# A change to a kernel

A Trainium2 kernel in raw Bass. Each change is traced through the code before it is run; then its result is given, and at the end why.

## The inputs

From the reference program:

~~~python
D_MODEL = 1024
BATCH = 1
SEQ = 512
DEPTH = 2
DEC_BATCH = 8
DEC_SEQ = 8
PAST_LEN = 1024
PAGE_SIZE = 128
HEAD_DIM = 64
MIX_WIDTH = D_MODEL
H_A = (MIX_WIDTH // 2) // HEAD_DIM
D_A = H_A * HEAD_DIM
D_B = MIX_WIDTH - D_A
G_B = 8
DG_B = D_B // G_B
H_C = (MIX_WIDTH // 2) // HEAD_DIM
D_C = H_C * HEAD_DIM
D_D = MIX_WIDTH - D_C
CHUNK = 128
QBLOCK = 128
CONV_W = 3
D_FF = 4 * D_MODEL
N_EVEN = (DEPTH + 1) // 2
N_ODD = DEPTH // 2
EPS = 1e-6
FORGET_BIAS = 2.0
EVEN_WIDTHS = (D_A, D_A, D_A, H_A, D_B, D_B)
ODD_WIDTHS = (D_C, D_C, D_C, D_D, D_D, D_D)
kernel_name = "fox_sgu_stickbreak_shortconv_decoder_step"
~~~

The reference program's inputs, by name, type and shape:

~~~text
x_prompt: float32 [1, 512, 1024]
x_sample: float32 [8, 8, 1024]
cache_fox_k: float32 [1, 80, 128, 8, 64]
cache_fox_v: float32 [1, 80, 128, 8, 64]
cache_fox_logf: float32 [1, 80, 128, 8]
cache_sb_k: float32 [1, 80, 128, 8, 64]
cache_sb_v: float32 [1, 80, 128, 8, 64]
state_conv: float32 [1, 8, 2, 512]
page_table: int32 [8, 8]
g_mix: float32 [2, 1024]
g_mlp: float32 [2, 1024]
g_final: float32 [1024]
w_up: float32 [2, 1024, 4096]
w_down: float32 [2, 4096, 1024]
w_in_even: float32 [1, 1024, 2568]
b_forget: float32 [1, 8]
sgu_g: float32 [1, 512]
sgu_b: float32 [1, 512]
w_spatial: float32 [1, 8, 128, 128]
b_spatial: float32 [1, 8, 128]
w_out_even: float32 [1, 1024, 1024]
w_in_odd: float32 [1, 1024, 3072]
conv_w: float32 [1, 3, 512]
w_out_odd: float32 [1, 1024, 1024]
~~~

## The kernel

This version passes the check below. Parts that the changes do not touch are left out, as marked.

~~~python
import concourse.bass as bass
from concourse import mybir
from contextlib import ExitStack
def trunk(nc, x_prompt, x_sample, cache_fox_k, cache_fox_v, cache_fox_logf, cache_sb_k, cache_sb_v, state_conv,
          page_table, g_mix, g_mlp, g_final, w_up, w_down, w_in_even, b_forget, sgu_g, sgu_b, w_spatial,
          b_spatial, w_out_even, w_in_odd, conv_w, w_out_odd,
          y_prompt, y_sample, p_fox_k, p_fox_v, p_fox_logf, p_sb_k, p_sb_v, p_conv,
          s_fox_k, s_fox_v, s_fox_logf, s_sb_k, s_sb_v, s_conv, s_sgu_v):
    F32, F32R, I32, BF16 = mybir.dt.float32, mybir.dt.float32r, mybir.dt.int32, mybir.dt.bfloat16
    ALU, ACT, AX = mybir.AluOpType, mybir.ActivationFunctionType, mybir.AxisListType
    ds = bass.ds
    P = 128
    NP = x_prompt.shape[1]
    NB, NT = x_sample.shape[0], x_sample.shape[1]
    NS = NB * NT
    T = NP + NS
    TH = T // 2
    DM = x_prompt.shape[2]
    KT = DM // P
    TT = NP // P
    NH, HD = cache_fox_k.shape[3], cache_fox_k.shape[4]
    DA = NH * HD
    CT = DA // P
    POOL = cache_fox_k.shape[1]
    PG = page_table.shape[1]
    FG = w_up.shape[2] // DM
    GB = w_spatial.shape[1]
    QS = float(HD) ** -0.5
    EPS = 1e-6
    NEG = -1e30
# ... lines 31 to 41 left out
    with ctx:
        at = [16512]
        def place(name, shape, dt, offset=None):
            n = 2 if dt == BF16 else 4
            for d in shape[1:]:
                n *= d
            if offset is None:
                offset = at[0]
                at[0] += (n + 31) // 32 * 32
            return nc.alloc_sbuf_tensor_at(name, shape, dt, offset=offset)
        X = place("X", [P, KT, T], F32)
        h_addr = at[0]
        HH = place("HH", [P, KT, T], F32R)
        HL = place("HL", [P, KT, T], F32R)
        Y = place("Y", [P, KT, T], F32, h_addr)
        WR = [place(f"WR{i}", [P, KT, P], F32) for i in range(2)]
        WH = [place(f"WH{i}", [P, KT, P], F32R) for i in range(2)]
        WL = [place(f"WL{i}", [P, KT, P], F32R) for i in range(2)]
        r_addr = at[0]
        R = place("R", [P, T], F32)
        SQS = place("SQS", [P, T], F32)
        TMP = place("TMP", [P, 2, T], F32)
        ident = place("ident", [P, P], F32)
        ones = place("ones", [P, P], F32)
        upto = place("upto", [P, P], F32)
        after_addr = at[0]
# ... lines 68 to 80 stand in the diff
        zeros_w = zero_col[:, 0:1].broadcast_to([P, NP])
        ones_w = ones[:, 0:1].broadcast_to([P, PG * P + NS])
        step_rep = place("step_rep", [NT, NB, NT], F32)
        n_vec = 5 * KT + 3 * CT
        vec = place("vec", [P, n_vec], F32)
# ... lines 86 to 90 left out
        head_rep = place("head_rep", [NB * NH, NB // 2, P], F32)
        D_past = place("D_past", [P, PG, NB, NH], F32)
        small = place("small", [P, 96], F32)
# ... lines 94 to 99 stand in the diff
        VN = place("VN", [P, TT + 1, DA], F32)
        v_feat_addr = arena + 2 * CT * T * 4
# ... lines 102 to 104 left out
        vec_rows = place("vec_rows", [n_vec, P], F32, vr_addr + 8192)
# ... lines 106 to 123 left out
        FT = place("FT", [NH, T], F32, wf_addr + 3 * KT * P * 4)
        at[0] = after_kn
        UE = place("UE", [P, CT, 2 + NP], F32)
        SE = place("SE", [P, CT, NB, 2 + NT], F32)
# ... lines 128 to 146 left out
        B = [ctx.enter_context(nc.psum_tensor(f"B{i}", [P, 512], F32)) for i in range(4)]
        B4 = ctx.enter_context(nc.psum_tensor("B4", [P, 512], F32))
        B5 = ctx.enter_context(nc.psum_tensor("B5", [P, 512], F32))
        B6 = ctx.enter_context(nc.psum_tensor("B6", [P, 512], F32))
        B7 = ctx.enter_context(nc.psum_tensor("B7", [P, 512], F32))
        B = B + [B4, B5, B6, B7]
        S = {}
        def sems(*names):
            for n in names:
# ... lines 156 to 170 stand in the diff
            sems(f"v_in{i}")
        sems("mask_rows", "mask_set", "stored_v", "rec", "srec", "ttr_sample")
        for L in range(2):
            sems(f"nat_turned{L}", f"nat_dve{L}", f"nat_act{L}", f"q_block{L}",
# ... lines 175 to 186 stand in the diff
                    body(it * 2 + (g0 + first + u), it * 2 + (i0 + first + u), u, "next")
            if last_plain:
                for u in range(2):
                    i = n - 2 + u
                    body(g0 + i, i0 + i, u, "next" if u == 0 else None)
# ... lines 192 to 199 left out
        G_IN, G_OUT, G_MLP = [G_IN0, G_IN1], [G_OUT0, G_OUT1], [G_MLP0, G_MLP1]
        n_b = [2 * CT, 3 * CT]
# ... lines 202 to 262 left out
        def pb_tile(i):
# ... lines 264 to 267 left out
        def nat_src(kind, c, i):
            t = {"k": PA[:, CT + c, :], "v": PA[:, 2 * CT + c, :], "g": PB[:, CT + c, :]}[kind]
            return t[:, i * P:min((i + 1) * P, T)]
        def nat_bank(L, n):
            return B[4 + n % 2] if L == 0 and n < NG else B[n % 4]
# ... lines 273 to 289 stand in the diff
                    sp.wait_ge(S["w_low"], g + 1)
                    sp.dma_start(WR[u][:, :, :], view[:, :, ds(i * P + col0, P)]).then_inc(S[f"w_loaded{u}"], 16)
                return body
# ... lines 293 to 302 left out
            for L in range(2):
# ... lines 304 to 334 left out
                unit_loop(sp, load_weights(out_v[L], 2 * P), G_OUT[L] + 2, KT - 2)
                g = G_MLP[L]
                for kind, grp in MLP_ORDER:
# ... lines 338 to 361 stand in the diff
                r = slice(HD * h, HD * h + HD)
                for m, cmp, fill in ((0, ALU.not_equal, 1.0), (1, ALU.is_ge, NEG), (2, ALU.is_gt, NEG)):
                    step(sel(out=mask_f[r, m], in_=mask_f[r, m], compare_op=cmp, fill=fill, base=0, pattern=[[HD, 2], [-1, P]], channel_multiplier=1))
# ... lines 365 to 381 left out
            for L in range(2):
# ... lines 383 to 398 left out
                else:
# ... lines 400 to 402 left out
                    pool.dma_start(p_conv[0, 0], tail_n[0:2, :]).then_inc(S["stored"], 16)
                    pool.dma_start(s_conv[0].rearrange("b r d -> (b r) d"), tail_n[2:2 + 2 * NB, :]).then_inc(S["stored"], 16)
                pool.wait_ge(S[f"nat_dve{L}"], nat_counts(L, "k")[0])
                pool.wait_ge(S[f"nat_act{L}"], nat_counts(L, "k")[1])
                pool.dma_start(tk_p[0, 0].rearrange("(i p) h d -> p i (h d)", p=P), KN[:, 0:TT, :]).then_inc(S["stored_kn"], 16)
                pool.dma_start(tk_s[0].rearrange("b t h d -> (b t) (h d)"), KN[0:NS, TT, :]).then_inc(S["stored_kn"], 16)
                pool.wait_ge(S[f"nat_dve{L}"], nat_counts(L, "v")[0])
# ... lines 410 to 418 stand in the diff
            nc.scalar.preload_act_table_set("natural_log_exp_and_others")
            act.sem_inc(S["evac_act"], 2)
            def cut_high(g):
                act.wait_ge(S[f"w_loaded{g % 2}"], 16 * (g // 2 + 1))
                if g > 1:
                    act.wait_ge(S["unit_done"], g)
                A(WH[g % 2][:], WR[g % 2][:], ACT.Copy).then_inc(S["w_high"], 1)
            def next_high(g, u, more):
                if more == "second":
                    cut_high(g + 2)
                if more != "next":
                    return
                act.wait_ge(S[f"w_loaded{1 - u}"], loads_after(g, u))
                act.wait_ge(S["unit_done"], g + 1)
                A(WH[1 - u][:], WR[1 - u][:], ACT.Copy).then_inc(S["w_high"], 1)
            def loads_after(g, u):
                return (g - u) * 8 + (16 if u == 0 else 32)
# ... lines 436 to 448 stand in the diff
            def evac_up(L, grp):
# ... lines 450 to 479 stand in the diff
            for L in range(2):
                if L == 1:
                    cut_high(G_IN[1] + 1)
                    norm(2)
                def copy_natural(n0, n1):
                    for n in range(n0, n1):
                        if n % 2 == 1:
# ... lines 487 to 489 left out
                            A(nat_dst(kind, i), nat_bank(L, n)[0:rows, :], ACT.Copy).then_inc(S[f"nat_act{L}"], 1)
                unit_loop(act, evac_in(pb_tile), G_IN[L], n_b[L], first_plain=True)
# ... lines 492 to 500 stand in the diff
                    A(LF[:, 2], LF[:, 1], ACT.Exp, scale=-1.0).then_inc(S["f_exp"], 1)
                    act.wait_ge(S["f_exp"], 1)
                    A(LF[:, 1], LF[:, 2], ACT.Ln, bias=1.0).then_inc(S["f_ln"], 1)
# ... lines 504 to 507 left out
                    A(rstd, rstd, ACT.Ln).then_inc(S["ln_scale"], 1)
                    act.wait_ge(S["ln_scale"], 1)
                    A(rstd, rstd, ACT.Exp, scale=-0.5).then_inc(S["ln_scale"], 1)
                    unit_loop(act, evac_in(pa_tile), G_QKV[L] + 2, 3 * CT - 2, i0=2)
# ... lines 512 to 517 stand in the diff
                    if c == 1:
# ... lines 519 to 523 left out
                def copy_ring(*ev):
# ... lines 525 to 530 left out
                    if kind == "new":
                        cols = slice(PG * P, PG * P + NS)
# ... lines 533 to 592 left out
                for s in range(SLOTS + 1):
# ... lines 594 to 612 left out
                    if q == 0 and p >= 2:
# ... lines 614 to 629 stand in the diff
            dve.sem_inc(S["evac_dve"], 2)
            dve.sem_inc(S["w_low"], 2)
            def cut_low(g, u):
                dve.wait_ge(S["w_high"], g + 1)
                V.tensor_tensor(WL[u][:], WR[u][:], WH[u][:].bitcast(F32), ALU.subtract).then_inc(S["w_low"], 1)
            def next_low(g, u, more):
                if more == "second":
# ... lines 637 to 649 stand in the diff
                    for h in range(2):
# ... lines 651 to 666 stand in the diff
                return body
            def norm(z):
                dve.wait_ge(S["rms_sum"], z + 1)
                for h in range(2):
                    last = V.tensor_scalar(R[:, h * TH:(h + 1) * TH], B[h][:, 0:TH], 1.0 / DM, EPS, ALU.mult, ALU.add)
# ... lines 672 to 715 stand in the diff
            for L in range(2):
# ... lines 717 to 723 stand in the diff
                            kind, i = NAT[L][n]
                            dve.wait_ge(S[f"nat_turned{L}"], n + 1)
# ... lines 726 to 731 stand in the diff
                        dve.wait_ge(S["lf_suffix_step"], PG - 1 - j)
# ... lines 733 to 738 stand in the diff
                                    bf[:].unsqueeze(1).broadcast_to([P, TT + 1, NH]), ALU.add).then_inc(S["f_biased"], 1)
                    dve.wait_ge(S["lf_tail"], 1)
                    V.tensor_copy(D_past[:].rearrange("p j b h -> p h b j"),
                                  B7[:, :].rearrange("p (h b j) -> p h b j", h=NH, j=PG)).then_inc(S["d_past"], 1)
                if L == 0:
                    dve.wait_ge(S["f_ln"], 1)
                    V.scalar_tensor_tensor(LF[:, 3], LF[:, 0], 0.0, LF[:, 1], ALU.min, ALU.subtract).then_inc(S["f_logf"], 1)
# ... lines 746 to 803 left out
                    V.tensor_tensor(PB[:, c, :], t, PB[:, c, :], ALU.mult).then_inc(S["sgu_out"], 1)
# ... lines 805 to 845 left out
                    evac_in(pa_tile)(G_QKV[L] + i, i, i % 2, "next")
# ... lines 847 to 971 left out
                for s in range(SLOTS + 1):
# ... lines 973 to 998 left out
# ... lines 999 to 1029 stand in the diff
                                last = M(B[2 * u + h][:, 0:TH], w[u][:, k, :], x[:, k, h * TH:(h + 1) * TH],
# ... lines 1031 to 1036 stand in the diff
                pe.wait_ge(S["evac_dve"], g + 2)
                for m, k in enumerate(order):
                    wait(k)
                    for u in range(2):
                        for n, (w, x) in enumerate(((WH, HH), (WH, HL), (WL, HH))):
                            for h in range(2):
                                last = M(B[2 * u + h][:, 0:TH], w[u][:, k, :], x[:, k, h * TH:(h + 1) * TH],
# ... lines 1044 to 1074 stand in the diff
                            pe.wait_ge(S[f"nat_dve{L}" if n % 2 == 0 else f"nat_act{L}"], (n - apart) // 2 + 1)
                        kind, i = NAT[L][n]
                        for c in range(CT):
                            src = nat_src(kind, c, i)
                            rows = P if i < TT else NS
# ... lines 1080 to 1085 stand in the diff
                    last.then_inc(S["lf_turned"], 1)
# ... lines 1087 to 1316 left out
                def attention_out(k):
                    if k == 0:
                        pe.wait_ge(S[f"o_low{L}"], NTASK)
                        name, count = ring_copied(L, len(RING[L]) - 1)
# ... lines 1321 to 1347 stand in the diff
_OUTS = [(1, 512, 1024), (8, 8, 1024), (1, 1, 512, 8, 64), (1, 1, 512, 8, 64), (1, 1, 512, 8), (1, 1, 512, 8, 64),
# ... lines 1349 to 1366 left out
~~~

## The check

Each version is built for the chip and then run in the instruction-level simulator with its race detector on. The run must end, and the outputs must be finite and agree with the reference within bounds. A version can fail by a data race, a semaphore race, a deadlock, NaN or inf, wrong values, a read of memory that it has not written, or a refusal by the build. The simulator fills memory that was never written with NaN and refuses most reads of bytes that still belong to an earlier tile.

## Change 1, to the kernel above

~~~diff
--- before.py
+++ after.py
@@ -68,13 +68,9 @@
         after = place("after", [P, P], F32)
         seq_upto = place("seq_upto", [P, NB, NT], F32)
         seq_same = place("seq_same", [NS, NB], F32)
-        low_addr = h_addr + KT * T * 4
-        mask_f = place("mask_f", [P, 3, 2, P], F32, low_addr)
         pick_half = place("pick_half", [P, 2, P], BF16)
         neg_late = [place(f"neg_late{i}", [P, 2, P], BF16) for i in range(2)]
         ident_b = place("ident_b", [P, P], BF16)
-        row_rep = place("row_rep", [2 * NT, NH, 2 * NT], F32, low_addr + 4096)
-        row_neg = place("row_neg", [2 * NT, 2, 2, NT], F32, low_addr + 8192)
         late_neg = place("late_neg", [P, 2, NB // 2, NS], BF16)
         stat = place("stat", [P, 32], F32)
         zero_col = place("zero_col", [P, 8], F32)
@@ -94,6 +90,13 @@
         arena = at[0]
         ffH = [place(f"ffH{i}", [P, KT, T], F32R, arena + i * 2 * KT * T * 4) for i in range(2)]
         ffL = [place(f"ffL{i}", [P, KT, T], F32R, arena + (i * 2 + 1) * KT * T * 4) for i in range(2)]
+        h2_addr = arena + 4 * KT * T * 4
+        H2H = place("H2H", [P, KT, T], F32R, h2_addr)
+        H2L = place("H2L", [P, KT, T], F32R, h2_addr + KT * T * 4)
+        low_addr = arena + 24576
+        mask_f = place("mask_f", [P, 3, 2, P], F32, low_addr)
+        row_rep = place("row_rep", [2 * NT, NH, 2 * NT], F32, low_addr + 4096)
+        row_neg = place("row_neg", [2 * NT, 2, 2, NT], F32, low_addr + 8192)
         at[0] = arena
         XN = place("XN", [P, TT + 1, DM], F32, arena)
         PA = place("PA", [P, 3 * CT, T], F32)
@@ -156,15 +159,15 @@
                 S[n] = ctx.enter_context(nc.semaphore(n))
         sems("w_loaded0", "w_loaded1", "w_high", "w_low", "unit_done", "evac_act", "evac_dve",
              "vec_in", "x_in", "small_in", "lfp_in", "sgu_in", "state_in", "pt_in", "wf_in",
-             "consts", "zeroed", "vec_turned", "x_turned", "x_copied", "x_squared", "x_summed",
-             "sum_step", "rms_sum", "rms_mean", "rms_ln", "rms_scale", "normed", "norm_high", "norm_low",
+             "consts", "zeroed", "vec_turned", "x_turned", "x_copied", "x_squared",
+             "sum_step", "rms_sum", "rms_mean", "rms_ln", "rms_scale", "h_high", "h_low", "ident_set", "y_gained", "tok_sum", "tok_mean", "tok_ln", "tok_scale", "y_scaled",
              "lf_turned", "lf_copied", "lf_suffix_step", "lf_suffixed", "lf_tail", "d_past",
              "wf_high", "wf_low", "f_logits", "f_copied", "f_turned", "f_biased", "f_abs", "f_exp", "f_ln", "f_logf", "F_sums",
-             "nbi_set", "relu_squared", "ff_high",
+             "relu_scaled", "relu_squared", "ff_high",
              "ws_turned", "ws_masked", "rep_done", "bd_set", "ln_step", "ln_var", "ln_scale", "ln_done", "mixed", "sgu_step", "sgu_out",
              "sgu_high", "sgu_low", "state_turned", "ue_set", "conv_step", "conv_out", "conv_high", "conv_low",
              "tail_set", "tail_turned", "tail_copied",
-             "y_turned", "y_copied", "stored", "stored_kn")
+             "y_turned", "y_copied", "stored", "stored_kn", "y_stored")
         for i in range(NK):
             sems(f"k_in{i}")
         for i in range(NV):
@@ -175,12 +178,13 @@
                  f"ring{L}", f"scores{L}", f"page_scored{L}", f"av{L}", f"v_used{L}", f"sample_av{L}",
                  f"ring_dve{L}", f"ring_act{L}", f"scores_read{L}", f"probs_raw{L}", f"probs{L}", f"o_high{L}", f"o_low{L}",
                  f"half_read{L}", f"sample_exp{L}", f"sample_probs{L}", f"o_copied{L}", f"os_high{L}", f"scan{L}")
+        H_OF = [(HH, HL), (H2H, H2L)] * 2
         NORM_G = [0, 2 * KT, KT, 3 * KT, 4 * KT]
         CONV_V = 5 * KT
-        def unit_loop(eng, body, g0, n, last_plain=False, first_plain=False, i0=0):
+        def unit_loop(eng, body, g0, n, last_plain=False, first_plain=False, i0=0, ahead=None):
             first = 2 if first_plain else 0
             for u in range(first):
-                body(g0 + u, i0 + u, u, "second" if u == 0 else None)
+                (ahead or body)(g0 + u, i0 + u, u, "second" if u == 0 else None)
             turns = (n - first) // 2 - (1 if last_plain else 0)
             with eng.Fori(0, turns) as it:
                 for u in range(2):
@@ -273,17 +277,20 @@
         def nat_dst(kind, i):
             t = {"k": KN, "v": VN, "g": GN}[kind]
             return t[:, i, :] if i < TT else t[0:NS, i, :]
-        N_STORES = 3 + 2 + 2
+        N_STORES = 3 + 2
         block = ctx.enter_context(nc.Block())
         @block.sync
         def _(sp):
-            sp.dma_start(XN[:, 0:TT, :], x_prompt[0].rearrange("(i p) d -> p i d", p=P)).then_inc(S["x_in"], 16)
-            sp.dma_start(XN[0:NS, TT, :], x_sample.rearrange("b t d -> (b t) d")).then_inc(S["x_in"], 16)
+            for h in range(2):
+                cols = slice(h * DM // 2, (h + 1) * DM // 2)
+                sp.dma_start(XN[:, 0:TT, cols], x_prompt[0].rearrange("(i p) d -> p i d", p=P)[:, :, cols]).then_inc(S["x_in"], 16)
+                sp.dma_start(XN[0:NS, TT, cols], x_sample.rearrange("b t d -> (b t) d")[:, cols]).then_inc(S["x_in"], 16)
+                if h == 0:
+                    sp.dma_start(vec_rows[0:2 * KT, :], g_mix.rearrange("l (k p) -> (l k) p", p=P)).then_inc(S["vec_in"], 16)
+                    sp.dma_start(vec_rows[2 * KT:4 * KT, :], g_mlp.rearrange("l (k p) -> (l k) p", p=P)).then_inc(S["vec_in"], 16)
+                    sp.dma_start(vec_rows[4 * KT:5 * KT, :], g_final.rearrange("(k p) -> k p", p=P)).then_inc(S["vec_in"], 16)
+                    sp.dma_start(vec_rows[5 * KT:n_vec, :], conv_w[0].rearrange("w (k p) -> (w k) p", p=P)).then_inc(S["vec_in"], 16)
             sp.dma_start(pages[0:1, :], page_table.rearrange("(o a) b -> o (a b)", o=1)).then_inc(S["pt_in"], 16)
-            sp.dma_start(vec_rows[0:2 * KT, :], g_mix.rearrange("l (k p) -> (l k) p", p=P)).then_inc(S["vec_in"], 16)
-            sp.dma_start(vec_rows[2 * KT:4 * KT, :], g_mlp.rearrange("l (k p) -> (l k) p", p=P)).then_inc(S["vec_in"], 16)
-            sp.dma_start(vec_rows[4 * KT:5 * KT, :], g_final.rearrange("(k p) -> k p", p=P)).then_inc(S["vec_in"], 16)
-            sp.dma_start(vec_rows[5 * KT:n_vec, :], conv_w[0].rearrange("w (k p) -> (w k) p", p=P)).then_inc(S["vec_in"], 16)
             sp.dma_start(bf[:, :], b_forget[0:1, :].partition_broadcast(P)).then_inc(S["small_in"], 16)
             def load_weights(view, col0):
                 def body(g, i, u, more):
@@ -338,24 +345,34 @@
                     view = up_v[L] if kind == "up" else dn_v[L][grp]
                     unit_loop(sp, load_weights(view, grp * DM if kind == "up" else 0), g, KT)
                     g += KT
+            for i in (TT, 0, 1, 2, 3):
+                if i == TT:
+                    sp.wait_ge(S["y_scaled"], 1)
+                    sp.dma_start(y_sample.rearrange("b t d -> (b t) d"), XN[0:NS, TT, :]).then_inc(S["y_stored"], 16)
+                else:
+                    sp.wait_ge(S["y_scaled"], i + 2)
+                    sp.dma_start(y_prompt[0].rearrange("(i p) d -> p i d", p=P)[:, i, :], XN[:, i, :]).then_inc(S["y_stored"], 16)
+            sp.wait_ge(S["y_stored"], (TT + 1) * 16)
             sp.wait_ge(S["stored"], N_STORES * 16)
             sp.wait_ge(S["stored_kn"], 4 * 16)
             sp.wait_ge(S["stored_v"], 4 * 16)
         @block.gpsimd
         def _(pool):
             g = nc.gpsimd
-            for t in (ident, zero_col, head_rep, step_rep, row_rep, row_neg, mask_f):
+            g.memset(ident[:], 0.0).then_inc(S["zeroed"], 1)
+            pool.wait_ge(S["zeroed"], 1)
+            g.affine_select(out=ident[:], in_=ident[:], compare_op=ALU.not_equal, fill=1.0, base=0, pattern=[[-1, P]], channel_multiplier=1).then_inc(S["ident_set"], 1)
+            for t in (zero_col, head_rep, step_rep, row_rep, row_neg, mask_f):
                 g.memset(t[:], 0.0)
             for t in (ones, upto, after, seq_upto, seq_same):
                 last = g.memset(t[:], 1.0)
             last.then_inc(S["zeroed"], 1)
-            pool.wait_ge(S["zeroed"], 1)
+            pool.wait_ge(S["zeroed"], 2)
             sel = g.affine_select
-            def step(ins, n=[1]):
+            def step(ins, n=[2]):
                 n[0] += 1
                 ins.then_inc(S["zeroed"], 1)
                 pool.wait_ge(S["zeroed"], n[0])
-            sel(out=ident[:], in_=ident[:], compare_op=ALU.not_equal, fill=1.0, base=0, pattern=[[-1, P]], channel_multiplier=1)
             sel(out=upto[:], in_=upto[:], compare_op=ALU.is_ge, fill=0.0, base=0, pattern=[[1, P]], channel_multiplier=-1)
             step(sel(out=after[:], in_=after[:], compare_op=ALU.is_gt, fill=0.0, base=0, pattern=[[-1, P]], channel_multiplier=1))
             for h in range(2):
@@ -410,9 +427,6 @@
                 pool.wait_ge(S[f"nat_act{L}"], nat_counts(L, "v")[1])
                 pool.dma_start(tv_p[0, 0].rearrange("(i p) h d -> p i (h d)", p=P), VN[:, 0:TT, :]).then_inc(S["stored_v"], 16)
                 pool.dma_start(tv_s[0].rearrange("b t h d -> (b t) (h d)"), VN[0:NS, TT, :]).then_inc(S["stored_v"], 16)
-            pool.wait_ge(S["y_copied"], KT)
-            pool.dma_start(y_prompt[0].rearrange("(i p) d -> p i d", p=P), XN[:, 0:TT, :]).then_inc(S["stored"], 16)
-            pool.dma_start(y_sample.rearrange("b t d -> (b t) d"), XN[0:NS, TT, :]).then_inc(S["stored"], 16)
         @block.scalar
         def _(act):
             A = nc.scalar.activation
@@ -436,13 +450,27 @@
             def evac_in(tile_of):
                 def body(g, i, u, more):
                     next_high(g, u, more)
-                    act.wait_ge(S["unit_done"], g + 2)
-                    A(tile_of(i)[:, 0:TH], B[2 * u][:, 0:TH], ACT.Copy).then_inc(S["evac_act"], 1)
+                    act.sem_inc(S["evac_act"], 1)
                 return body
-            def evac_sq(g, i, u, more):
-                next_high(g, u, more)
-                act.wait_ge(S["evac_dve"], g + 3)
-                A(TMP[:, u, :], X[:, ds(i, 1), :], ACT.Square).then_inc(S["evac_act"], 1)
+            def split_high(z, k):
+                gain = vec[:, NORM_G[z] + k:NORM_G[z] + k + 1]
+                if z < 4:
+                    A(H_OF[z][0][:, k, :], X[:, k, :], ACT.Copy, scale=gain).then_inc(S["h_high"], 1)
+                else:
+                    A(Y[:, k, :], X[:, k, :], ACT.Copy, scale=gain).then_inc(S["y_gained"], 1)
+            def evac_sq(z):
+                def body(g, i, u, more):
+                    next_high(g, u, more)
+                    act.wait_ge(S["evac_dve"], g + 3)
+                    split_high(z, i)
+                    A(TMP[:, u, :], X[:, i, :], ACT.Square).then_inc(S["evac_act"], 1)
+                    if z == 4 and i >= 1:
+                        y_natural(i - 1)
+                return body
+            def y_natural(k):
+                act.wait_ge(S["y_turned"], k + 1)
+                A(XN[:, 0:TT, k * P:(k + 1) * P], B[4 + 2 * (k % 2)][:, :].rearrange("p (i c) -> p i c", c=P), ACT.Copy)
+                A(XN[0:NS, TT, k * P:(k + 1) * P], B[5 + 2 * (k % 2)][0:NS, 0:P], ACT.Copy).then_inc(S["y_copied"], 1)
             def evac_none(g, i, u, more):
                 next_high(g, u, more)
                 act.sem_inc(S["evac_act"], 1)
@@ -450,30 +478,28 @@
                 m0 = L * FG * KT + grp * KT
                 def body(g, i, u, more):
                     next_high(g, u, more)
-                    act.wait_ge(S["unit_done"], g + 2)
-                    act.wait_ge(S["evac_dve"], g + 1)
-                    for h in range(2):
-                        last = A(TMP[:, u, h * TH:(h + 1) * TH], B[2 * u + h][:, 0:TH], ACT.Relu)
-                    last.then_inc(S["evac_act"], 1)
+                    act.wait_ge(S["relu_scaled"], i + (m0 + 1))
+                    A(TMP[:, u, :], TMP[:, u, :], ACT.Square).then_inc(S["relu_squared"], 1)
                     act.wait_ge(S["relu_squared"], i + (m0 + 1))
                     A(ffH[grp % 2][:, ds(i, 1), :], TMP[:, u, :], ACT.Copy).then_inc(S["ff_high"], 1)
+                    act.sem_inc(S["evac_act"], 1)
                 return body
             def norm(z):
                 act.wait_ge(S["rms_mean"], z + 1)
                 A(R[:], R[:], ACT.Ln).then_inc(S["rms_ln"], 1)
                 act.wait_ge(S["rms_ln"], z + 1)
                 A(R[:], R[:], ACT.Exp, scale=-0.5).then_inc(S["rms_scale"], 1)
-                for k in range(KT):
-                    act.wait_ge(S["normed"], z * KT + k + 1)
-                    if z < 4:
-                        A(HH[:, k, :], TMP[:, k % 2, :], ACT.Copy).then_inc(S["norm_high"], 1)
+            act.wait_ge(S["vec_turned"], 2)
             for k in range(KT):
-                act.wait_ge(S["x_copied"], k + 1)
+                act.wait_ge(S["x_turned"], k + 1)
+                A(X[:, k, 0:NP], B[2 * (k % 2)][:, :], ACT.Copy).then_inc(S["x_copied"], 1)
+                act.wait_ge(S["x_copied"], 2 * k + 2)
+                split_high(0, k)
                 if k >= 2:
-                    act.wait_ge(S["x_summed"], k - 1)
+                    act.wait_ge(S["sum_step"], k - 1)
                 A(TMP[:, k % 2, :], X[:, k, :], ACT.Square).then_inc(S["x_squared"], 1)
-            cut_high(0)
-            cut_high(1)
+                if k in (0, 1):
+                    cut_high(k)
             norm(0)
             act.wait_ge(S["wf_in"], 16)
             A(WFH[:], WF[:], ACT.Copy).then_inc(S["wf_high"], 1)
@@ -492,9 +518,6 @@
                 if L == 0:
                     act.wait_ge(S["lf_turned"], 1)
                     A(lf_pos[:].rearrange("p h b j -> p (h b j)"), B7[:, :], ACT.Copy).then_inc(S["lf_copied"], 1)
-                    act.wait_ge(S["f_logits"], 1)
-                    A(FT[:, 0:TH], B4[0:NH, 0:TH], ACT.Copy)
-                    A(FT[:, TH:T], B5[0:NH, 0:TH], ACT.Copy).then_inc(S["f_copied"], 1)
                     act.wait_ge(S["f_biased"], 1)
                     A(LF[:, 1], LF[:, 0], ACT.Abs).then_inc(S["f_abs"], 1)
                     act.wait_ge(S["f_abs"], 1)
@@ -512,6 +535,7 @@
                 else:
                     unit_loop(act, evac_in(pa_tile), G_QKV[L], 3 * CT)
                 name = "sgu" if L == 0 else "conv"
+                act.wait_ge(S["unit_done"], G_OUT[L] + 1)
                 for c in range(CT):
                     act.wait_ge(S[f"{name}_out"], c + 1)
                     A(HH[:, CT + c, :], PB[:, c, :], ACT.Copy).then_inc(S[f"{name}_high"], 1)
@@ -614,16 +638,30 @@
                         sample_out_high(p - 2)
                 if L == 1:
                     nc.scalar.preload_act_table_set("natural_log_exp_and_others")
-                unit_loop(act, evac_sq, G_OUT[L], KT, first_plain=True)
+                for i in range(KT):
+                    evac_sq(1 + 2 * L)(G_OUT[L] + i, i, i % 2, "second" if i == 0 else None if i == 1 else "next")
                 cut_high(G_MLP[L] + 1)
                 norm(1 + 2 * L)
                 g = G_MLP[L]
                 for n, (kind, grp) in enumerate(MLP_ORDER):
                     last = L == 1 and n == len(MLP_ORDER) - 1
-                    body = evac_up(L, grp) if kind == "up" else evac_sq if grp == FG - 1 else evac_none
-                    unit_loop(act, body, g, KT, last, n == 0)
+                    if kind == "down" and grp == FG - 1:
+                        for i in range(KT):
+                            evac_sq(2 + 2 * L)(g + i, i, i % 2, None if last and i == KT - 1 else "next")
+                    else:
+                        unit_loop(act, evac_up(L, grp) if kind == "up" else evac_none, g, KT, first_plain=n == 0)
                     g += KT
-            norm(4)
+            y_natural(KT - 1)
+            rt = small[:, 0:TT + 1]
+            act.wait_ge(S["tok_mean"], 1)
+            A(rt, rt, ACT.Ln).then_inc(S["tok_ln"], 1)
+            act.wait_ge(S["tok_ln"], 1)
+            A(rt, rt, ACT.Exp, scale=-0.5).then_inc(S["tok_scale"], 1)
+            act.wait_ge(S["tok_scale"], 1)
+            act.wait_ge(S["y_scaled"], 2)
+            A(XN[:, 1, :], XN[:, 1, :], ACT.Copy, scale=small[:, 1:2]).then_inc(S["y_scaled"], 1)
+            act.wait_ge(S["y_scaled"], 4)
+            A(XN[:, 3, :], XN[:, 3, :], ACT.Copy, scale=small[:, 3:4]).then_inc(S["y_scaled"], 1)
         @block.vector
         def _(dve):
             V = nc.vector
@@ -637,13 +675,20 @@
                     cut_low(g + 2, u)
                 if more == "next":
                     cut_low(g + 1, 1 - u)
-            def evac_in(tile_of):
+            def evac_in(tile_of, b0=0):
                 def body(g, i, u, more):
                     next_low(g, u, more)
                     dve.wait_ge(S["unit_done"], g + 2)
-                    V.tensor_copy(tile_of(i)[:, TH:T], B[2 * u + 1][:, 0:TH]).then_inc(S["evac_dve"], 1)
+                    for h in range(2):
+                        cols = slice(h * TH, (h + 1) * TH)
+                        done = V.tensor_tensor(tile_of(i)[:, cols], B[b0 + 2 * u + h][:, 0:TH], R[:, cols], ALU.mult)
+                    done.then_inc(S["evac_dve"], 1)
                 return body
-            def evac_add(squares):
+            def split_low(z, k):
+                gain = vec[:, NORM_G[z] + k:NORM_G[z] + k + 1]
+                dve.wait_ge(S["h_high"], z * KT + k + 1)
+                V.scalar_tensor_tensor(H_OF[z][1][:, k, :], X[:, k, :], gain, H_OF[z][0][:, k, :].bitcast(F32), ALU.mult, ALU.subtract).then_inc(S["h_low"], 1)
+            def evac_add(z):
                 def body(g, i, u, more):
                     next_low(g, u, more)
                     dve.wait_ge(S["unit_done"], g + 2)
@@ -651,16 +696,21 @@
                         x = X[:, ds(i, 1), h * TH:(h + 1) * TH].rearrange("p o t -> p (o t)")
                         last = V.tensor_tensor(x, B[2 * u + h][:, 0:TH], x, ALU.add)
                     last.then_inc(S["evac_dve"], 1)
-                    if squares:
+                    if z is not None:
+                        if z < 4:
+                            split_low(z, i)
                         dve.wait_ge(S["evac_act"], g + 3)
                         V.tensor_tensor(SQS[:], SQS[:], TMP[:, u, :], ALU.add).then_inc(S["sum_step"], 1)
                 return body
-            def evac_up(L, grp):
+            def evac_up(L, grp, b0=0):
                 m0 = L * FG * KT + grp * KT
                 def body(g, i, u, more):
                     next_low(g, u, more)
-                    dve.wait_ge(S["evac_act"], g + 3)
-                    V.tensor_tensor(TMP[:, u, :], TMP[:, u, :], TMP[:, u, :], ALU.mult).then_inc(S["relu_squared"], 1)
+                    dve.wait_ge(S["unit_done"], g + 2)
+                    for h in range(2):
+                        cols = slice(h * TH, (h + 1) * TH)
+                        done = V.scalar_tensor_tensor(TMP[:, u, cols], B[b0 + 2 * u + h][:, 0:TH], 0.0, R[:, cols], ALU.max, ALU.mult)
+                    done.then_inc(S["relu_scaled"], 1)
                     dve.wait_ge(S["ff_high"], i + (m0 + 1))
                     V.tensor_tensor(ffL[grp % 2][:, ds(i, 1), :], TMP[:, u, :].unsqueeze(1),
                                     ffH[grp % 2][:, ds(i, 1), :].bitcast(F32), ALU.subtract).then_inc(S["evac_dve"], 1)
@@ -672,44 +722,19 @@
                 last.then_inc(S["rms_mean"], 1)
                 V.memset(SQS[:], 0.0)
                 dve.wait_ge(S["rms_scale"], z + 1)
-                def scale(k):
-                    gain = vec[:, NORM_G[z] + k:NORM_G[z] + k + 1]
-                    dst = TMP[:, k % 2, :] if z < 4 else Y[:, k, :]
-                    V.scalar_tensor_tensor(dst, X[:, k, :], gain, R[:], ALU.mult, ALU.mult).then_inc(S["normed"], 1)
-                scale(0)
-                for k in range(KT):
-                    if k + 1 < KT:
-                        if 1 <= k and z < 4:
-                            dve.wait_ge(S["norm_low"], z * KT + k)
-                        scale(k + 1)
-                    if z < 4:
-                        dve.wait_ge(S["norm_high"], z * KT + k + 1)
-                        V.tensor_tensor(HL[:, k, :], TMP[:, k % 2, :], HH[:, k, :].bitcast(F32), ALU.subtract).then_inc(S["norm_low"], 1)
-            dve.wait_ge(S["consts"], 1)
-            V.tensor_copy(pick_half[:], mask_f[:, 0])
-            for m in range(2):
-                V.tensor_copy(neg_late[m][:], mask_f[:, 1 + m])
-            V.tensor_copy(ident_b[:], ident[:])
-            V.memset(late_neg[:], NEG).then_inc(S["mask_set"], 1)
-            dve.wait_ge(S["mask_set"], 1)
             dve.wait_ge(S["vec_turned"], 1)
-            V.tensor_copy(vec[:], B[6][:, 0:n_vec])
-            dve.wait_ge(S["mask_rows"], 1)
-            for p in range(NB // 2):
-                V.tensor_copy(late_neg[:, 0, p, 2 * NT * p:2 * NT * (p + 1)], B[7][:, 0:2 * NT])
-                V.tensor_copy(late_neg[:, 1, p, 2 * NT * p:2 * NT * (p + 1)], B[7][:, 2 * NT:4 * NT]).then_inc(S["mask_set"], 1)
+            V.tensor_copy(vec[:], B[6][:, 0:n_vec]).then_inc(S["vec_turned"], 1)
             for k in range(KT):
                 dve.wait_ge(S["x_turned"], k + 1)
-                V.tensor_copy(X[:, k, 0:NP], B[2 * (k % 2)][:, :])
                 V.tensor_copy(X[:, k, NP:T], B[2 * (k % 2) + 1][:, 0:NS]).then_inc(S["x_copied"], 1)
+                split_low(0, k)
                 dve.wait_ge(S["x_squared"], k + 1)
                 if k == 0:
-                    V.tensor_copy(SQS[:], TMP[:, 0, :]).then_inc(S["x_summed"], 1)
+                    V.tensor_copy(SQS[:], TMP[:, 0, :]).then_inc(S["sum_step"], 1)
                 else:
-                    dve.wait_ge(S["x_summed"], k)
-                    V.tensor_tensor(SQS[:], SQS[:], TMP[:, k % 2, :], ALU.add).then_inc(S["x_summed"], 1)
-            cut_low(0, 0)
-            cut_low(1, 1)
+                    V.tensor_tensor(SQS[:], SQS[:], TMP[:, k % 2, :], ALU.add).then_inc(S["sum_step"], 1)
+                if k in (0, 1):
+                    cut_low(k, k)
             norm(0)
             dve.wait_ge(S["wf_high"], 1)
             V.tensor_tensor(WFL[:], WF[:], WFH[:].bitcast(F32), ALU.subtract).then_inc(S["wf_low"], 1)
@@ -717,7 +742,7 @@
                 if L == 1:
                     cut_low(G_IN[1] + 1, 1)
                     norm(2)
-                unit_loop(dve, evac_in(pb_tile), G_IN[L], n_b[L], first_plain=True)
+                unit_loop(dve, evac_in(pb_tile), G_IN[L], n_b[L], first_plain=True, ahead=evac_in(pb_tile, 4))
                 def copy_natural(n0, n1):
                     for n in range(n0, n1):
                         if n % 2 == 0:
@@ -726,6 +751,17 @@
                             rows = P if i < TT else NS
                             V.tensor_copy(nat_dst(kind, i), nat_bank(L, n)[0:rows, :]).then_inc(S[f"nat_dve{L}"], 1)
                 if L == 0:
+                    dve.wait_ge(S["consts"], 1)
+                    V.tensor_copy(pick_half[:], mask_f[:, 0])
+                    for m in range(2):
+                        V.tensor_copy(neg_late[m][:], mask_f[:, 1 + m])
+                    V.tensor_copy(ident_b[:], ident[:])
+                    V.memset(late_neg[:], NEG).then_inc(S["mask_set"], 1)
+                    dve.wait_ge(S["mask_set"], 1)
+                    dve.wait_ge(S["mask_rows"], 1)
+                    for p in range(NB // 2):
+                        V.tensor_copy(late_neg[:, 0, p, 2 * NT * p:2 * NT * (p + 1)], B[6][:, 0:2 * NT])
+                        V.tensor_copy(late_neg[:, 1, p, 2 * NT * p:2 * NT * (p + 1)], B[6][:, 2 * NT:4 * NT]).then_inc(S["mask_set"], 1)
                     dve.wait_ge(S["lf_copied"], 1)
                     V.memset(lf_suf[:, :, :, PG - 1:PG], 0.0).then_inc(S["lf_suffix_step"], 1)
                     for j in range(PG - 2, -1, -1):
@@ -733,6 +769,9 @@
                         V.tensor_tensor(lf_suf[:, :, :, j], lf_suf[:, :, :, j + 1], lf_pos[:, :, :, j + 1], ALU.add).then_inc(S["lf_suffix_step"], 1)
                     dve.wait_ge(S["lf_suffix_step"], PG)
                     V.memset(small[:, 95:96], 0.0).then_inc(S["lf_suffixed"], 1)
+                    dve.wait_ge(S["f_logits"], 1)
+                    V.tensor_tensor(FT[:, 0:TH], B4[0:NH, 0:TH], R[0:NH, 0:TH], ALU.mult)
+                    V.tensor_tensor(FT[:, TH:T], B5[0:NH, 0:TH], R[0:NH, TH:T], ALU.mult).then_inc(S["f_copied"], 1)
                     dve.wait_ge(S["f_turned"], 1)
                     dve.wait_ge(S["small_in"], 16)
                     V.tensor_tensor(LF[:, 0], B[6][:, 0:(TT + 1) * NH].rearrange("p (i h) -> p i h", h=NH),
@@ -999,31 +1038,42 @@
                     if q == 0 and p >= 2:
                         sample_out_low(p - 2)
                 V.memset(SQS[:], 0.0)
-                unit_loop(dve, evac_add(True), G_OUT[L], KT, first_plain=True)
                 dve.wait_ge(S["stored_v"], 32 * (L + 1))
+                for i in range(KT):
+                    evac_add(1 + 2 * L)(G_OUT[L] + i, i, i % 2, "second" if i == 0 else None if i == 1 else "next")
                 cut_low(G_MLP[L] + 1, 1)
                 norm(1 + 2 * L)
                 g = G_MLP[L]
                 for n, (kind, grp) in enumerate(MLP_ORDER):
                     last = L == 1 and n == len(MLP_ORDER) - 1
-                    body = evac_up(L, grp) if kind == "up" else evac_add(grp == FG - 1)
-                    unit_loop(dve, body, g, KT, last, n == 0)
+                    if kind == "down" and grp == FG - 1:
+                        for i in range(KT):
+                            evac_add(2 + 2 * L)(g + i, i, i % 2, None if last and i == KT - 1 else "next")
+                    else:
+                        unit_loop(dve, evac_up(L, grp) if kind == "up" else evac_add(None), g, KT, first_plain=n == 0,
+                                  ahead=evac_up(L, grp, 4) if n == 0 else None)
                     g += KT
-            norm(4)
-            for k in range(KT):
-                dve.wait_ge(S["y_turned"], k + 1)
-                V.tensor_copy(XN[:, 0:TT, k * P:(k + 1) * P], B[2 * (k % 2)][:, :].rearrange("p (i c) -> p i c", c=P))
-                V.tensor_copy(XN[0:NS, TT, k * P:(k + 1) * P], B[2 * (k % 2) + 1][0:NS, 0:P]).then_inc(S["y_copied"], 1)
+            dve.wait_ge(S["tok_sum"], 1)
+            V.memset(small[:, 0:TT + 1], 1.0).then_inc(S["ln_step"], 1)
+            dve.wait_ge(S["ln_step"], 6)
+            V.tensor_scalar(small[:, 0:TT], B[0][:, 0:TT], 1.0 / DM, EPS, ALU.mult, ALU.add)
+            V.tensor_scalar(small[0:NS, TT:TT + 1], B[0][0:NS, TT:TT + 1], 1.0 / DM, EPS, ALU.mult, ALU.add).then_inc(S["tok_mean"], 1)
+            dve.wait_ge(S["tok_scale"], 1)
+            dve.wait_ge(S["y_copied"], KT)
+            V.tensor_scalar(XN[0:NS, TT, :], XN[0:NS, TT, :], small[0:NS, TT:TT + 1], None, ALU.mult).then_inc(S["y_scaled"], 1)
+            V.tensor_scalar(XN[:, 0, :], XN[:, 0, :], small[:, 0:1], None, ALU.mult).then_inc(S["y_scaled"], 1)
+            dve.wait_ge(S["y_scaled"], 3)
+            V.tensor_scalar(XN[:, 2, :], XN[:, 2, :], small[:, 2:3], None, ALU.mult).then_inc(S["y_scaled"], 1)
         @block.tensor
         def _(pe):
             M = nc.tensor.matmul
             TR = nc.tensor.transpose
             pe.sem_inc(S["unit_done"], 1)
-            def unit(hi, lo):
+            def unit(hi, lo, behind=0):
                 def body(g, i, u, more):
                     pe.wait_ge(S["w_low"], g + 3)
-                    pe.wait_ge(S["evac_act"], g + 1)
-                    pe.wait_ge(S["evac_dve"], g + 1)
+                    pe.wait_ge(S["evac_act"], g + (1 - behind))
+                    pe.wait_ge(S["evac_dve"], g + (1 - behind))
                     for k in range(KT):
                         for n, (w, x) in enumerate(((WH, hi), (WH, lo), (WL, hi))):
                             for h in range(2):
@@ -1031,6 +1081,13 @@
                                          start=(k == 0 and n == 0), stop=(k == KT - 1 and n == 2))
                     last.then_inc(S["unit_done"], 1)
                 return body
+            def turn_y(k):
+                pe.wait_ge(S["y_gained"], k + 1)
+                if k >= 2:
+                    pe.wait_ge(S["y_copied"], k - 1)
+                for i in range(TT):
+                    TR(B[4 + 2 * (k % 2)][:, i * P:(i + 1) * P], Y[:, k, i * P:(i + 1) * P], ident[:])
+                TR(B[5 + 2 * (k % 2)][0:NS, 0:P], Y[:, k, NP:T], ident[:]).then_inc(S["y_turned"], 1)
             def first_pair(g, order, wait):
                 pe.wait_ge(S["w_low"], g + 4)
                 pe.wait_ge(S["evac_act"], g + 2)
@@ -1044,31 +1101,61 @@
                                          start=(m == 0 and n == 0), stop=(m == KT - 1 and n == 2))
                         if m == KT - 1:
                             last.then_inc(S["unit_done"], 1)
-            def pair_after_norm(z, g):
-                first_pair(g, range(KT), lambda k: pe.wait_ge(S["norm_low"], z * KT + k + 1))
-            def rms(z, name, value):
-                pe.wait_ge(S[name], value)
+            def chunk(z, g, u, k, first, last):
+                hi, lo = H_OF[z]
+                for n, (w, x) in enumerate(((WH, hi), (WH, lo), (WL, hi))):
+                    for h in range(2):
+                        done = M(B[4 + 2 * u + h][:, 0:TH], w[u][:, k, :], x[:, k, h * TH:(h + 1) * TH],
+                                 start=(first and n == 0), stop=(last and n == 2))
+                if last:
+                    done.then_inc(S["unit_done"], 1)
+            def rms(z):
+                pe.wait_ge(S["sum_step"], (z + 1) * KT)
                 for h in range(2):
                     last = M(B[h][:, 0:TH], ones[:], SQS[:, h * TH:(h + 1) * TH], start=True, stop=True)
                 last.then_inc(S["rms_sum"], 1)
-            pe.wait_ge(S["consts"], 1)
+            def pair_across(z, g):
+                for u in range(2):
+                    pe.wait_ge(S["w_low"], g + 3 + u)
+                    for k in range(KT - 1):
+                        pe.wait_ge(S["h_low"], z * KT + k + 1)
+                        chunk(z, g, u, k, k == 0, False)
+                rms(z)
+                pe.wait_ge(S["h_low"], (z + 1) * KT)
+                for u in range(2):
+                    chunk(z, g, u, KT - 1, False, True)
+            def two_behind(z, g):
+                pe.wait_ge(S["rms_mean"], z + 1)
+                hi, lo = H_OF[z]
+                for u in range(2):
+                    unit(hi, lo, 2)(g + u, u, u, None)
+            pe.wait_ge(S["ident_set"], 1)
             pe.wait_ge(S["vec_in"], 64)
             TR(B[6][:, 0:n_vec], vec_rows[:], ident[0:n_vec, 0:n_vec]).then_inc(S["vec_turned"], 1)
-            M(B[7][:, 0:4 * NT], row_rep[:].rearrange("p h r -> p (h r)"), row_neg[:].rearrange("p m b t -> p (m b t)"),
-              start=True, stop=True).then_inc(S["mask_rows"], 1)
-            pe.wait_ge(S["x_in"], 32)
-            for k in range(KT):
+            def turn_x(k):
+                pe.wait_ge(S["x_in"], 32 if k < KT // 2 else 64)
                 if k >= 2:
-                    pe.wait_ge(S["x_copied"], k - 1)
+                    pe.wait_ge(S["x_copied"], 2 * k - 2)
                 for i in range(TT):
                     TR(B[2 * (k % 2)][:, i * P:(i + 1) * P], XN[:, i, k * P:(k + 1) * P], ident[:])
                 TR(B[2 * (k % 2) + 1][:, 0:NS], XN[0:NS, TT, k * P:(k + 1) * P], ident[0:NS, 0:NS]).then_inc(S["x_turned"], 1)
-            rms(0, "x_summed", KT)
+            turn_x(0)
+            turn_x(1)
+            pe.wait_ge(S["consts"], 1)
+            pe.wait_ge(S["w_low"], 4)
+            for k in range(KT):
+                if k + 2 < KT:
+                    turn_x(k + 2)
+                pe.wait_ge(S["h_low"], k + 1)
+                for u in range(2):
+                    chunk(0, 0, u, k, k == 0, k == KT - 1)
+            pe.wait_ge(S["x_copied"], 2 * KT)
+            rms(0)
             for L in range(2):
                 if L == 1:
-                    rms(2, "sum_step", 2 * KT)
-                pair_after_norm(2 * L, G_IN[L])
-                unit_loop(pe, unit(HH, HL), G_IN[L] + 2, n_b[L] - 2)
+                    pair_across(2, G_IN[1])
+                two_behind(2 * L, G_IN[L] + 2)
+                unit_loop(pe, unit(HH, HL), G_IN[L] + 4, n_b[L] - 4)
                 def natural(n0, n1, apart):
                     for n in range(n0, n1):
                         if n >= n0 + apart:
@@ -1080,6 +1167,8 @@
                             last = TR(nat_bank(L, n)[0:rows, c * P:(c + 1) * P], src, ident[:])
                         last.then_inc(S[f"nat_turned{L}"], 1)
                 if L == 0:
+                    M(B[6][:, 0:4 * NT], row_rep[:].rearrange("p h r -> p (h r)"), row_neg[:].rearrange("p m b t -> p (m b t)"),
+                      start=True, stop=True).then_inc(S["mask_rows"], 1)
                     pe.wait_ge(S["lfp_in"], 16 * NB * PG)
                     for h in range(NH):
                         last = TR(B[7][:, h * NB * PG:(h + 1) * NB * PG], lf_raw[:, :, h], ident[0:NB * PG, 0:NB * PG])
@@ -1321,27 +1410,30 @@
                         pe.wait_ge(S[name], count)
                 first_pair(G_OUT[L], [*range(CT, KT), *range(CT)], attention_out)
                 unit_loop(pe, unit(HH, HL), G_OUT[L] + 2, KT - 2)
-                rms(1 + 2 * L, "sum_step", (2 * L + 1) * KT)
-                pair_after_norm(1 + 2 * L, G_MLP[L])
+                pair_across(1 + 2 * L, G_MLP[L])
+                two_behind(1 + 2 * L, G_MLP[L] + 2)
                 g = G_MLP[L]
                 up_end = {}
                 for n, (kind, grp) in enumerate(MLP_ORDER):
                     if kind == "up":
-                        first = 2 if n == 0 else 0
-                        unit_loop(pe, unit(HH, HL), g + first, KT - first)
+                        first = 4 if n == 0 else 0
+                        unit_loop(pe, unit(H2H, H2L), g + first, KT - first)
                         up_end[grp] = g + KT - 1
                     else:
                         pe.wait_ge(S["evac_dve"], up_end[grp] + 3)
-                        unit_loop(pe, unit(ffH[grp % 2], ffL[grp % 2]), g, KT)
+                        if L == 1 and grp == FG - 1:
+                            for i in range(KT):
+                                unit(ffH[grp % 2], ffL[grp % 2])(g + i, i, i % 2, None)
+                                if i >= 1:
+                                    turn_y(i - 1)
+                        else:
+                            unit_loop(pe, unit(ffH[grp % 2], ffL[grp % 2]), g, KT)
                     g += KT
-            rms(4, "sum_step", 4 * KT)
-            for k in range(KT):
-                pe.wait_ge(S["normed"], 4 * KT + k + 1)
-                if k >= 2:
-                    pe.wait_ge(S["y_copied"], k - 1)
-                for i in range(TT):
-                    TR(B[2 * (k % 2)][:, i * P:(i + 1) * P], Y[:, k, i * P:(i + 1) * P], ident[:])
-                TR(B[2 * (k % 2) + 1][0:NS, 0:P], Y[:, k, NP:T], ident[:]).then_inc(S["y_turned"], 1)
+            turn_y(KT - 1)
+            pe.wait_ge(S["sum_step"], 5 * KT)
+            for i in range(TT + 1):
+                done = M(B[0][0:P if i < TT else NS, i:i + 1], SQS[:, i * P:min((i + 1) * P, T)], ones[:, 0:1], start=True, stop=True)
+            done.then_inc(S["tok_sum"], 1)
 _INS = ["x_prompt", "x_sample", "cache_fox_k", "cache_fox_v", "cache_fox_logf", "cache_sb_k", "cache_sb_v", "state_conv",
         "page_table", "g_mix", "g_mlp", "g_final", "w_up", "w_down", "w_in_even", "b_forget", "sgu_g", "sgu_b",
         "w_spatial", "b_spatial", "w_out_even", "w_in_odd", "conv_w", "w_out_odd"]
~~~

### Trace

1. The diff, in order.
- Placement: `mask_f`, `row_rep` and `row_neg` move from HL to `arena + 24576`. New `H2H` and `H2L` lie at `arena + 4*KT*T*4`.
- Semaphores: new `h_high`, `h_low`, `ident_set`, `y_gained`, `tok_*`, `y_scaled`, `relu_scaled` and `y_stored`. `x_summed`, `normed` and `norm_*` go. `H_OF` and `ahead` are added.
- SP: x comes in two column halves, four DMAs on `x_in`, with the vec DMAs between. The y stores move to SP.
- Pool: `ident` is built first; `zeroed` counts shift by one.
- ACT: splits unnormalised X times gain, squares the relu, turns y naturally.
- DVE: multiplies by R when evacuating, reads B4 to B7 through `ahead`, splits low parts.
- PE: `chunk`, `pair_across`, `two_behind`, `turn_x`, `turn_y` and per-token sums in B0.

2. Placement. KT*T*4 = 8*576*4 = 18432, so H2 covers arena+73728 to arena+110592. The printed places up to `small` end at 115872 (16512 + 55296 + 24576 + 9216 + 10272 for the constants through `small`). Adding 110592 gives 226464 of 229376 bytes, without the omitted lines 86 to 90. The omitted sizes decide the total, and nothing printed exceeds the limit.

3. Do the moved masks get overwritten before use? PA is 12*2304 = 27648 bytes from arena and VN follows. `mask_f`, 24576 to 27648, lies in PA tiles 10 and 11. `row_rep` at 28672 and `row_neg` at 32768 lie in VN. XN ends at 20480. DVE reads `mask_f` before its QKV evacuations in program order, and PE issues the `mask_rows` matmul before any natural turn. Those orders, with DVE's own wait on `mask_set` 1 after the `mask_f` reads, close it for the printed writers.

4. Pool counts. The ident memset makes `zeroed` 1, the select increments `ident_set`, the group's last memset makes 2, and `step` starts at n=[2], so its first wait is 3. The counts agree.

5. Startup X copies. ACT and DVE both increment `x_copied`. At k=0 ACT waits for 2, at k=7 for 16. Can ACT's next copy stand in for DVE's current one? ACT reaches copy k+1 only after passing 2k+2, and DVE reaches k+1 only after `h_high` k+1, which ACT posts after that same wait. `turn_x(2)` waits for 2, `turn_x(7)` for 12; both copies of tile k-2 are necessarily in. Closed.

6. SQS accumulation drops its wait on `x_summed`. Between two adds DVE runs a `tensor_copy` and the `split_low` op. The Trainium skill's VectorE page says one intervening DVE op removes the stale same-engine read. What orders the adds here is a chain: DVE's `tensor_copy` increments `x_copied` behind the last add, ACT waits for it before it posts `h_high`, and DVE waits for `h_high` in `split_low`.

7. vec: PE turns it into B6, DVE copies and makes `vec_turned` 2, ACT waits for 2. `chunk(0)` writes B6 only after `h_low` 1, which follows the copy on DVE. Closed.

8. Input loads. SP issues, with no wait between:
`sp.dma_start(XN[:, 0:TT, cols], ...).then_inc(S["x_in"], 16)`
`sp.dma_start(XN[0:NS, TT, cols], ...).then_inc(S["x_in"], 16)`
for h=0 and again for h=1. The total is 64. PE has
`pe.wait_ge(S["x_in"], 32 if k < KT // 2 else 64)`.
For k=0 to 3 the value 32 is meant to be the two h=0 DMAs; k=4 to 7 wait for all four. Can 32 be met otherwise? The h=1 DMAs increment the same semaphore while the h=0 ones may be in flight. Partial counts from several DMAs can sum to 32.

9. Does the SP queue order them? The skill's DMA page says completion is not FIFO per issuing engine, and that two in-flight DMAs on one semaphore let a later one's increments fill an earlier one's count. The vec DMAs between them carry another semaphore and no wait. PE's earlier waits, `ident_set` 1 and `vec_in` 64, name semaphores of Pool and the vec loads, not `x_in`. `vec_in` at 64 shows those four landed; whether it also shows the h=0 x loads ahead of them on SP's queue is left open here. Nothing orders the h=1 increments after the wait for 32. Before the change the wait for 32 was the full total; now it is a mid-stream value.

10. `pair_across` and `two_behind`. For z=1, units G and G+1 use B4 to B7, `rms` uses B0 and B1, and `two_behind` waits `rms_mean` 2. Unit G+2 waits evacuations for g-1 = G+1, which with the initial 2 means units through G-2; G+3 means through G-1. Those were the last users of B0/B1 and B2/B3. Weights for G+2 come from the "second" body, for G+3 from the first loop body once `unit_done` is G+3. No cycle appears. `unit` G+4 waits through G+2, so the `ahead` reads are finished before the loop passes on.

11. MLP up: DVE writes TMP, `relu_scaled` i+m0+1, ACT squares in place, waits its own `relu_squared`, copies to ffH, DVE subtracts. TMP[u] is reused only after DVE's own subtraction. Closed. R stays live through QKV; whether an omitted tile shares `r_addr` cannot be told.

12. H2 writes: DVE waits `stored_v` before G_OUT's evacuations, and ACT's `split_high` waits `evac_dve` g+3 behind that. VN ends at arena+37888, below H2's start at arena+73728, so it is not under H2.

13. Tail: `sum_step` reaches 40 = 5*KT before B0 is reused. `y_scaled` runs 1, 2 on DVE, 3 on ACT, 4 on DVE, 5 on ACT, each waiting for the one before the engine switch. `ln_step` 6 needs five earlier increments in omitted lines.

14. Weighing: most new handshakes close. The wait at 32 on `x_in` is the likeliest fault, at the start of the run, before any other suspect. The forecast is a semaphore race, a wait that increments of the wrong DMAs can meet.

Verdict before the run: it fails with a semaphore race (chance of passing: 17 in 100).

### Result

The version passed the check. It also gave the right result on a Trainium2 chip.

## Why change 1 passed

A near version failed with a data race:

~~~text
RaceCondition: Single-core race (core 0)
WRITE(HH_50) without proper synchronization with prior op READ(HH_50) which is PE instruction #1108, but this WRITE is only synchronized with PE instructions through #1079.
Prior Instruction I-10634 :  PE Matmult out=[dt.float32@B2_set:[[512, 128], [1, 288]]] in=[dt.float32r@HH_50_set+2304:[[4608, 128], [1, 288]], dt.float32r@WL1_58_set+512:[[1024, 128], [1, 128]]] start_tensor_calc=False stop_tensor_calc=False tile_size=(128, 128) tile_position=(0, 0) 
[cut]
~~~

From that version to this one (the hunks that bear on the fault; 4 others are left out):

~~~diff
--- before.py
+++ after.py
@@ -535,4 +536,5 @@
                     unit_loop(act, evac_in(pa_tile), G_QKV[L], 3 * CT)
                 name = "sgu" if L == 0 else "conv"
+                act.wait_ge(S["unit_done"], G_OUT[L] + 1)
                 for c in range(CT):
                     act.wait_ge(S[f"{name}_out"], c + 1)
~~~

The weakest place is ACT's write `A(HH[:, CT + c, :], PB[:, c, :], ACT.Copy)`. HH is still the moving operand of the QKV units. The old `evac_in` on ACT held `act.wait_ge(S["unit_done"], g + 2)`; the change leaves only `act.sem_inc(S["evac_act"], 1)`. What remains is `next_high`'s `unit_done >= g + 1`. With PE's initial increment, at the last QKV unit, g = G_OUT[L] - 1, that proves units only through G_OUT[L] - 2. The added `act.wait_ge(S["unit_done"], G_OUT[L] + 1)` covers the last unit before HH is overwritten.

The near version lacked that line. Its message names an HH write unsynchronised with PE #1108, which reads `HH_50_set+2304` with `WL1_58` into `B2_set`. B2 and WL1 mean u = 1, the last unit's parity. The strides are 4608 and 1024, so in elements the offsets are 4 * 576 and 4 * 128, k = 4 = CT. The write is therefore likely `HH[:, CT, :]`; the message does not print it. The rule, from the code and message: a writer on another engine must wait for the reader's completion.

The trace in hindsight. No step visited the wait removed from ACT's `evac_in`; step 10 followed units and banks but not ACT's later HH write. It should have compared `next_high`'s g + 1 with the removed g + 2, then read `act.wait_ge(S["unit_done"], G_OUT[L] + 1)`.

Step 14 and the verdict assumed that the checker would report `pe.wait_ge(S["x_in"], 32 if k < KT // 2 else 64)`. It did not. The DMA page does say that DMAs in flight on one semaphore can fill a wait early; the correct chip result is not proof that the order is guaranteed. The premise of steps 8 and 9 leaves out that, by the same page, each engine's increment lands only after that engine's earlier writes, so `vec_in` 64 likely covers the h=0 x loads ahead of the vec loads on SP's queue; the forecast of failure under this check was wrong. The passing version still has this wait. Why the checker accepts it is not shown.

The counts in steps 2, 3, 4 and 13 recount correctly.

To carry over. When a change moves an evacuation off an engine, list the buffers that engine later overwrites and check what still proves the last reading matmul finished.
